# A change to a kernel

A Trainium2 kernel in raw Bass. Each change is traced through the code before it is run; then its result is given, and at the end why.

## The inputs

From the reference program:

~~~python
D_MODEL = 1024
BATCH = 1
SEQ = 128
DEPTH = 1
DEC_BATCH = 1
DEC_SEQ = 1024
PAST_LEN = 128
GRID_W = 64
MLA_HEADS = 4
MLA_NOPE = 128
MLA_ROPE = 64
MLA_QK = MLA_NOPE + MLA_ROPE
MLA_V = 128
Q_RANK = 512
KV_RANK = 256
ROPE_AXIS = MLA_ROPE // 2
ROPE_BASE = 10000.0
Q_BLOCK = 128
RET_HEADS = 4
RET_DK = 128
RET_DV = 128
RET_CHUNK = 128
IN_SIZES = (Q_RANK, KV_RANK, MLA_ROPE, RET_HEADS * RET_DK, RET_HEADS * RET_DK, RET_HEADS * RET_DV, RET_HEADS * RET_DV)
IN_DIM = Q_RANK + KV_RANK + MLA_ROPE + 2 * RET_HEADS * RET_DK + 2 * RET_HEADS * RET_DV
MIX_DIM = MLA_HEADS * MLA_V + RET_HEADS * RET_DV
PEER_HEADS = 8
PEER_QDIM = 256
PEER_HALF = PEER_QDIM // 2
N_KEYS = 128
N_EXPERTS = N_KEYS * N_KEYS
PEER_TOPK = 16
PEER_BLOCK = 128
EPS = 1e-6
kernel_name = "hybrid_mla_retention_peer_diffusion_step"
~~~

The reference program's inputs, by name, type and shape:

~~~text
x_prompt: float32 [1, 128, 1024]
x_sample: float32 [1, 1024, 1024]
c: float32 [1, 1024]
cache_ckv: float32 [1, 1, 128, 256]
cache_krope: float32 [1, 1, 128, 64]
state_ret: float32 [1, 1, 2, 4, 128, 128]
c_ctx: float32 [1024]
w_ada: float32 [1, 1024, 6144]
b_ada: float32 [1, 6144]
norm1_w: float32 [1, 1024]
w_in: float32 [1, 1024, 2880]
q_norm_w: float32 [1, 512]
w_uq: float32 [1, 512, 768]
kv_norm_w: float32 [1, 256]
w_ukv: float32 [1, 256, 1024]
q_head_norm_w: float32 [1, 192]
k_head_norm_w: float32 [1, 192]
ret_decay_logit: float32 [1, 2, 4]
ret_gn_w: float32 [1, 512]
w_out: float32 [1, 1024, 1024]
norm2_w: float32 [1, 1024]
w_pq: float32 [1, 1024, 2048]
sub_keys1: float32 [1, 128, 128]
sub_keys2: float32 [1, 128, 128]
u_table: float32 [1, 16384, 1024]
v_table: float32 [1, 16384, 1024]
~~~

## The kernel

This version passes the check below. Parts that the changes do not touch are left out, as marked.

~~~python
import itertools
import numpy as np
import concourse.bass as bass
from concourse import mybir
from contextlib import ExitStack
F32 = mybir.dt.float32
F32R = mybir.dt.float32r
U16 = mybir.dt.uint16
U32 = mybir.dt.uint32
BF16 = mybir.dt.bfloat16
F16 = mybir.dt.float16
ALU = mybir.AluOpType
# ... lines 13 to 16 left out
KD = D // P
TILES = 9
# ... lines 19 to 85 left out
        self.eng, self.sem, self.base, self.n = eng, sem, 0, 0
# ... lines 87 to 118 left out
def stage_modulation(nc, sem, m, keep, a):
    CHUNKS, ORDER = 8, (1, 0, 4, 3)
    QUARTERS, RING, DEPTH = 4, 4, 8
    UNITS, KU = QUARTERS * CHUNKS, KD // QUARTERS
# ... lines 123 to 125 left out
    sc_both, sc_upper, sel = keep.sc_both, keep.sc_upper, keep.sel
# ... lines 127 to 138 left out
    prow = m.ps("prow", [P, 2, 512])
# ... lines 140 to 144 left out
        sem(x) for x in ("sig_done", "cond_full", "sc_ready", "ada_hi_full", "ada_lo_full", "unit_done", "rows_done", "post_done"))
    mod_done = sem("mod_done")
    dve_a, act_a, lg_ready, ln_in, ln_out, rel_done = (
        sem(x) for x in ("dve_a", "act_a", "lg_ready", "ln_in", "ln_out", "rel_done"))
    ss, rms, rec, xn_full, turned, modulated_full, hi_full, lo_full = (
        sem(x) for x in ("first_ss", "first_rms", "first_rec", "first_xn", "first_turned", "first_mod", "first_hi", "first_lo"))
# ... lines 151 to 156 left out
    with nc.Block() as block:
        @block.sync
        def _(sp):
            def load(u):
                wait_count(sp, ada_lo_full, u - DEPTH + 1)
                c, q = divmod(u, QUARTERS)
# ... lines 163 to 165 left out
            for u in range(QUARTERS):
# ... lines 167 to 174 left out
            for u in range(QUARTERS, DEPTH):
# ... lines 176 to 194 left out
        def _(pe):
            def unit(u):
                (c, q), s = divmod(u, QUARTERS), u % RING
# ... lines 198 to 200 left out
                for k in range(KU):
                    kk = q * KU + k
                    nc.tensor.matmul(prow[0:4, c % 2, :], sc_both[:, kk, :], wa_hi[s][:, k, :], start=kk == 0, stop=False)
                    last = nc.tensor.matmul(prow[0:4, c % 2, :], sc_upper[:, kk, :], wa_lo[s][:, k, :], start=False, stop=kk == KD - 1)
# ... lines 205 to 211 left out
            def turn(t):
# ... lines 213 to 218 left out
            for c in range(CHUNKS):
                for q in range(QUARTERS):
                    unit(QUARTERS * c + q)
# ... lines 222 to 225 left out
                if c == 3:
                    turn(0)
                if c == 6:
                    turn(1)
            post(CHUNKS - 1)
        @block.vector
        def _(dve):
# ... lines 233 to 237 left out
            nc.vector.tensor_copy(sc_both[:, :, 0:2], scT[:])
            nc.vector.tensor_copy(sc_upper[:, :, 0:2], scT[:])
            nc.vector.tensor_sub(sc_upper[:, :, 2:4], scT[:], scT[:]).then_inc(cond_full, 1)
            dve.wait_ge(cond_full, 2)
            nc.vector.tensor_sub(sc_both[:, :, 2:4], scT[:], sc_both[:, :, 0:2].bitcast(F32)).then_inc(sc_ready, 1)
# ... lines 243 to 260 left out
            def biased(c):
                dve.wait_ge(unit_done, QUARTERS * (c + 1))
                dve.wait_ge(bias_in, 16)
                wait_count(dve, post_done, c - 2)
                nc.vector.tensor_add(mrow[c % 3], prow[0:4, c % 2, :], bias[:, at(c):at(c) + 512]).then_inc(rows_done, 1)
# ... lines 266 to 283 left out
                nc.vector.tensor_sub(keep.h_first[1][t][:], hT[:], keep.h_first[0][t][:].bitcast(F32)).then_inc(lo_full, 1)
            for c in range(CHUNKS):
                for q in range(QUARTERS):
                    residue(QUARTERS * c + q)
                    if c and q == 1:
                        biased(c - 1)
                if c == 1:
                    dve.wait_ge(rel_done, 1)
                    nc.vector.tensor_scalar(keep.dec[:, 2:4, :], keep.dec[:, 2:4, :], float(P ** -0.5), None, ALU.mult)
                if c == 2:
                    normalised(0)
                if c == 5:
                    columns_kept(0)
                    normalised(1)
                if c == 6:
                    halves(0)
            biased(CHUNKS - 1)
            halves(1)
            columns_kept(1)
        @block.scalar
        def _(act):
            act.wait_ge(small_in, 32)
            nc.scalar.activation(sig[:], cT[:], ACT.Sigmoid).then_inc(sig_done, 1)
            nc.scalar.activation(dk[:, 0, :], logit[:], ACT.Abs).then_inc(act_a, 1)
            act.wait_ge(act_a, 1)
            nc.scalar.activation(dk[:, 0, :], dk[:, 0, :], ACT.Exp, scale=-1.0).then_inc(ln_in, 1)
            act.wait_ge(ln_out, 1)
            nc.scalar.activation(dk[:, 4, :], dk[:, 1, :], ACT.Ln).then_inc(act_a, 1)
            def upper(u):
                act.wait_ge(raw_in[u % DEPTH], u // DEPTH * 16 + 16)
                wait_count(act, unit_done, u - RING + 1)
                nc.scalar.activation(wa_hi[u % RING][:], wada[u % DEPTH][:], ACT.Copy).then_inc(ada_hi_full, 1)
            def squares(t):
                act.wait_ge(x_in[t], 16)
                nc.scalar.activation(hT[:].rearrange("p k c -> p (k c)"), xt[t], ACT.Square, accum_out=st[t][:, 0:1]).then_inc(ss, 1)
                act.wait_ge(ss, t + 1)
                nc.scalar.activation(st[t][:, 1:2], st[t][:, 0:1], ACT.Sqrt, scale=1.0 / D, bias=keep.cols[:, 4:5]).then_inc(rms, 1)
            def modulated(t):
                act.wait_ge(turned, t + 1)
                act.wait_ge(mod_done, 1)
                wait_count(act, lo_full, t)
                c = 0 if t == 0 else 1
                for k in range(KD):
                    last = nc.scalar.activation(hT[:, k, :], pT[:, k, :], ACT.Identity, scale=keep.mod[:, 0, c, k:k + 1],
                                                bias=keep.mod[:, 1, c, k:k + 1])
                last.then_inc(modulated_full, 1)
            for u in range(UNITS):
                upper(u)
                if u == 3:
                    act.wait_ge(lg_ready, 1)
                    act.wait_ge(const_in, 80)
                    for n, (dirn, col) in enumerate(((0, 0), (1, 1), (0, 2), (1, 3))):
                        nc.scalar.activation(keep.dec[:, n, :], keep.log_decay[:, dirn * 4:dirn * 4 + 4], ACT.Exp, scale=keep.cols[:, col:col + 1])
                    nc.scalar.activation(keep.cdec[:], keep.log_decay[:], ACT.Exp, scale=keep.cols[:, 5:6]).then_inc(rel_done, 1)
                if u == 7:
                    squares(0)
                    squares(1)
                if u == 25:
                    modulated(0)
            modulated(1)
def stage_project(nc, sem, m, keep, a):
    CHUNKS, PARTS = IN_DIM // CHUNK, 4
    KP = KD // PARTS
    xt = [m.sb(f"xt{i}", [P, D]) for i in range(2)]
    xn = m.sb("xn", [P, D])
    hT = m.sb("hT", [P, KD, P])
    st = [m.sb(f"st{i}", [P, 3]) for i in range(2)]
    FIRST = 2
    h_hi = [*keep.h_first[0], *(m.sb(f"h_hi{t}", [P, KD, P], F32R) for t in range(FIRST, TILES))]
    h_lo = [*keep.h_first[1], *(m.sb(f"h_lo{t}", [P, KD, P], F32R) for t in range(FIRST, TILES))]
    zs = [m.sb(f"z_rows{i}", [P, CHUNK]) for i in range(3)]
    pT = m.ps("pT", [P, KD, P])
    prow, pgate = m.ps("gate_prow", [P, 2, 512]), m.ps("gate_sum", [P, 512])
    pz = [m.ps(f"pz{i}", [P, 512]) for i in range(3)]
    m_rows = m.sb("u_rows_more", [P, D])
    RING = EARLY_PIECES // 2
    as_columns = lambda x: x.rearrange("p (e k i) -> p e k i", e=4, k=PIECE)
    raws = [as_columns(x) for x in (xt[0][:], xt[1][:], xn[:], hT[:].rearrange("p k c -> p (k c)"))[0:RING]]
    flat = keep.pairsT[:].rearrange("p r t -> p (r t)")
    rows = [x.rearrange("p (f k d) -> p f k d", f=4, k=PIECE) for x in (*(flat[:, i * D:(i + 1) * D] for i in range(3)), m_rows[:])]
# ... lines 364 to 380 stand in the diff
    ss_done, rms_done, rstd_done, xn_full, T_full, mod_full, hi_full, h_full = (
        sem(x) for x in ("ss_done", "rms_done", "rstd_done", "xn_full", "T_full", "mod_full", "proj_hi_full", "h_full"))
    whi_full, w_full, z_full, z_read, ctx_in, waited = (
        sem(x) for x in ("whi_full", "w_full", "z_full", "z_read", "ctx_in", "split_waited"))
    xv = a["x"].rearrange("(t p) d -> t p d", p=P)
    w_in_v = a["w_in"].rearrange("(k p) n -> p k n", p=P)
    w_hi, w_lo = keep.w_hi, keep.w_lo
    uT = a["uT"].rearrange("(m a) p k i -> m (a p) k i", a=4).rearrange("m (x e) k i -> m x e k i", e=4)
    u_rows = keep.u_rows.rearrange("(m x f) (k d) -> m x f k d", x=P, f=4, k=KD)
    def columns(src, c, t):
        return src[(c - 1) * (EARLY_PIECES // 2) + t // 2][:, :, t % 2 * PIECE:t % 2 * PIECE + PIECE]
    def chunks(eng, body):
        body(0, 0)
        with eng.Fori(0, (CHUNKS - 1) // 2) as k:
            body(k * 2 + 1, 1)
            body(k * 2 + 2, 0)
    with nc.Block() as block:
        @block.sync
        def _(sp):
            def load(c, q):
                sp.wait_ge(w_full, c * PARTS + q - 1)
                sp.dma_start(keep.w_raw[q % 2][:], w_in_v[:, q * KP:(q + 1) * KP, bass.ds(c * CHUNK, CHUNK)]).then_inc(keep.w_in_in[q % 2], 16)
            def load_gate(u):
                c, q = divmod(u, QUARTERS)
                at = (2, 5)[c // 2] * D + c % 2 * 512
                wait_count(sp, gate_lo_full, u - RAWS + 1)
                sp.dma_start(gate_raw[u % RAWS], wv[:, q * 2:q * 2 + 2, at:at + 512]).then_inc(gate_raw_in[u % RAWS], 16)
            for t in range(FIRST, FIRST + 2):
                sp.dma_start(xt[t % 2][:], xv[t]).then_inc(x_in[t % 2], 16)
            for u in range(RAWS):
                load_gate(u)
            for q in range(2):
                load(1, q)
            for g, part in enumerate((2, 5)):
                sp.dma_start(gate_rows[:, g], a["b_ada"][part * D:(part + 1) * D].partition_broadcast(2)).then_inc(gate_bias_in, 16)
            for u in range(RAWS, GATES * QUARTERS):
                load_gate(u)
            sp.dma_start(keep.z1[:, CTX, Q_RANK:Q_RANK + KV_RANK], a["cache_ckv"]).then_inc(ctx_in, 16)
            sp.dma_start(keep.z1[:, CTX, Q_RANK + KV_RANK:Z_ATT], a["cache_krope"]).then_inc(ctx_in, 16)
            def load_keys(c, t):
                sp.wait_ge(turned, (c - 1) * EARLY_PIECES + t + 1)
                sp.dma_start(raws[t % RING], columns(uT, c, t)).then_inc(u_in[t % RING], 16)
            for q in range(2, PARTS):
                load(1, q)
            for g in range(2):
                sp.wait_ge(gate_kept, 2 * g + 2)
                sp.dma_start(keep.gate_dram[g], gate_rows[:, g]).then_inc(keep.gate_out, 16)
            sp.wait_ge(h_full, TILES)
            sp.wait_ge(keep.gate_out, 32)
            for tile, name in ((keep.kvn, "kv_norm"), (keep.wkh, "k_head_norm"), (keep.wqh, "q_head_norm")):
                sp.dma_start(tile[:], a[name].partition_broadcast(P)).then_inc(keep.norms_in, 16)
            sp.dma_start(keep.qncol[:], a["q_norm_cols"]).then_inc(keep.norms_in, 16)
            sp.dma_start(keep.w_uq, a["w_uq"].rearrange("(k p) n -> p k n", p=P)).then_inc(keep.uq_in, 16)
            with sp.Fori(1, CHUNKS - 1) as c:
                for t in range(EARLY_PIECES):
                    load_keys(c, t)
                    if t % 2 and t // 2 < PARTS:
                        load(c + 1, t // 2)
            for t in range(EARLY_PIECES):
                load_keys(CHUNKS - 1, t)
            sp.wait_ge(ctx_in, 32)
            for i in range(RING):
                sp.wait_ge(row_out[i], 16 * 2 * (CHUNKS - 1))
            for i in range(3):
                sp.wait_ge(z_out[i], 16 * 3 * (CHUNKS - 2))
        @block.gpsimd
# ... lines 447 to 454 stand in the diff
                    part, raw = slice(q * KP, (q + 1) * KP), keep.w_raw[q % 2]
                    pool.wait_ge(keep.w_in_in[q % 2], c * (PARTS // 2 * 16) + (q // 2 * 16 + 16))
                    pool.sem_inc(waited, 1)
                    nc.gpsimd.tensor_copy(w_hi[s][:, part, :], raw[:]).then_inc(whi_full, 1)
                    pool.wait_ge(whi_full, c * PARTS + q + 1)
# ... lines 460 to 471 stand in the diff
                split(k * 2 + 1, 1)
                split(k * 2 + 2, 0)
        @block.scalar
        def _(act):
            act.sem_inc(z_read, 3)
# ... lines 477 to 483 stand in the diff
            def modulated(t):
                act.wait_ge(T_full, t + 1)
                if t + 2 < TILES:
                    act.dma_start(xt[t % 2][:], xv[t + 2]).then_inc(x_in[t % 2], 16)
                wait_count(act, h_full, t)
                c = 0 if t == 0 else 1
                for k in range(KD):
# ... lines 491 to 496 stand in the diff
                nc.scalar.activation(gate_row[c % 2], prow[0:4, c % 2, :], ACT.Copy).then_inc(gate_row_full, 1)
            def evict(c, t):
                act.wait_ge(z_full, (c + 1) * TILES + t + 1)
                bank = pz[t % 3]
                if isinstance(c, int) and c < 2:
                    nc.scalar.activation(keep.z1[:, t, c * CHUNK:(c + 1) * CHUNK], bank[:, 0:CHUNK], ACT.Copy).then_inc(z_read, 1)
                    return
                if isinstance(c, int):
                    nc.scalar.activation(keep.z1[:, t, 2 * CHUNK:Z_ATT], bank[:, 0:CHUNK - CUT], ACT.Copy)
                    wait_count(act, z_out[t % 3], t // 3 * 16)
                    nc.scalar.activation(zs[t % 3][:, 0:CUT], bank[:, CHUNK - CUT:CHUNK], ACT.Copy).then_inc(z_read, 1)
                    act.wait_ge(z_read, c * TILES + t + 4)
                    act.dma_start(keep.z_dram[t][:, 0:CUT], zs[t % 3][:, 0:CUT]).then_inc(z_out[t % 3], 16)
                    return
                act.wait_ge(z_out[t % 3], c * 48 + (t // 3 * 16 - 96))
                nc.scalar.activation(zs[t % 3][:], bank[:, 0:CHUNK], ACT.Copy).then_inc(z_read, 1)
                act.wait_ge(z_read, c * TILES + t + 4)
                act.dma_start(keep.z_dram[t][:, bass.ds(c * CHUNK - Z_ATT, CHUNK)], zs[t % 3][:]).then_inc(z_out[t % 3], 16)
            def store_rows(c, t):
                act.wait_ge(turned, (c - 1) * EARLY_PIECES + (t + RING + 1))
                act.dma_start(columns(u_rows, c, t), rows[t % RING]).then_inc(row_out[t % RING], 16)
# ... lines 518 to 523 stand in the diff
                        squares(t + 1)
# ... lines 525 to 530 stand in the diff
            def late_chunk(c):
                for t in range(TILES):
                    evict(c, t)
                    if t < EARLY_PIECES:
                        store_rows(c, t)
            late_chunk(1)
            late_chunk(2)
            with act.Fori(3, CHUNKS) as c:
                late_chunk(c)
        @block.vector
        def _(dve):
            def normalised(t):
                s = t % 2
                dve.wait_ge(rms_done, t + 1)
                nc.vector.reciprocal(st[s][:, 2:3], st[s][:, 1:2]).then_inc(rstd_done, 1)
                dve.wait_ge(rstd_done, t + 1)
# ... lines 547 to 555 stand in the diff
                row = gate_rows[:, c // 2, gate_half(c)]
                nc.vector.tensor_add(row, pgate[0:2, :], row).then_inc(gate_kept, 1)
# ... lines 558 to 577 stand in the diff
            dve.sem_inc(turned, RING)
            def turn_rows(c):
                for t in range(EARLY_PIECES):
                    n, use = t % RING, (c - 1) * 2 + t // RING
                    dve.wait_ge(u_in[n], use * 16 + 16)
                    wait_count(dve, row_out[n], use * 16)
                    turned_piece(nc, rows[n], raws[n]).then_inc(turned, 1)
            turn_rows(1)
            with dve.Fori(2, CHUNKS) as c:
                turn_rows(c)
        @block.tensor
        def _(pe):
            pe.sem_inc(z_full, TILES)
            pe.sem_inc(T_full, FIRST)
            def transposed(t):
                pe.wait_ge(xn_full, t + 1)
                pe.wait_ge(mod_full, t)
                for k in range(KD):
                    last = nc.tensor.transpose(pT[:, k, :], xn[:, k * P:(k + 1) * P], keep.ident)
                last.then_inc(T_full, 1)
            def multiply(c, s, t):
                pe.wait_ge(z_read, c * TILES + t + 1)
                for k in range(KD):
                    for n, (h, w) in enumerate(((h_hi, w_hi), (h_hi, w_lo), (h_lo, w_hi))):
                        last = nc.tensor.matmul(pz[t % 3][:, 0:CHUNK], h[t][:, k, :], w[s][:, k, :], start=k == n == 0, stop=k == KD - 1 and n == 2)
                last.then_inc(z_full, 1)
            def gate_units(t):
                for u in UNITS_AT.get(t, ()):
                    c, q = divmod(u, QUARTERS)
                    pe.wait_ge(gate_lo_full, u + 1)
                    if q == 0:
# ... lines 609 to 616 stand in the diff
                    pe.wait_ge(gate_row_full, c + 1)
                    wait_count(pe, gate_kept, c)
                    nc.tensor.matmul(pgate[0:2, :], keep.sel[:, :, 0], gate_row[c % 2], start=True, stop=True).then_inc(gate_full, 1)
            def chunk(c, s):
                first = isinstance(c, int)
                pe.wait_ge(w_full, c * PARTS + PARTS)
                for t in range(TILES):
                    if first:
                        if FIRST <= t + 1 < TILES:
                            transposed(t + 1)
                        pe.wait_ge(h_full, t + 1)
                    multiply(c, s, t)
                    if first and c == 0:
                        gate_units(t)
            chunks(pe, chunk)
def stage_qkv(nc, named, m, keep, a):
    sem = lambda x: named("qkv_" + x)
    w_hi, w_lo = m.sb("uq_hi", [P, 4, HEADS * QK], F32R), m.sb("uq_lo", [P, 4, HEADS * QK], F32R)
    w_ukv = m.sb("w_ukv", [P, 2, HEADS * 2 * P])
    w_raw, qncol, kvn, wqh, wkh = keep.w_uq, keep.qncol, keep.kvn, keep.wqh, keep.wkh
    rope = m.sb("rope", [P, TILES + 1, 2, ROPE])
    st = [m.sb(f"qst{i}", [P, 8]) for i in range(4)]
    hst = [m.sb(f"hst{i}", [P, 3, 8]) for i in range(2)]
    cqT_hi, cqT_lo = ([m.sb(f"cqT_{x}{i}", [P, 4, P], F32R) for i in range(2)] for x in ("hi", "lo"))
    qs = [m.sb(f"qs{i}", [P, HEADS, QK]) for i in range(2)]
    ks = m.sb("ks", [P, HEADS, NOPE])
    k_rows, q_rows = m.sb("k_rows", [P, 2, 2, 2 * ROPE], F32R), m.sb("q_rows", [P, HEADS, 2, ROPE], F32R)
    scratch = keep.pairsT[:].rearrange("p r t -> p (r t)")
    sizes = {"q_sq": HEADS * QK, "k_sq": HEADS * NOPE, "z_sq": Q_RANK + ROPE, "ckvT": KV_RANK, "m1": HEADS * ROPE, "m2": HEADS * ROPE,
             "qr": HEADS * ROPE, "kr": HEADS * ROPE, "ckvn": KV_RANK}
    starts = dict(zip(sizes, itertools.accumulate(sizes.values(), initial=0)))
    q_sq, k_sq, z_junk, first_ckvT, m1, m2, qr, kr, ckvn = (scratch[:, starts[x]:starts[x] + sizes[x]] for x in sizes)
    ckvT = [first_ckvT.rearrange("p (a k) -> p a k", a=2), m.sb("ckvT1", [P, 2, P])[:]]
    by_head = lambda x: x.rearrange("p (h c) -> p h c", h=HEADS)
    ALL = TILES + 1
    kv_junk = keep.kn_hi[:, 0:2, CTX * P:ALL * P]
    km = keep.mix[:].rearrange("p t c -> p (t c)")[:, ALL * Z_ATT:ALL * (Z_ATT + ROPE)].rearrange("p (t c) -> p t c", c=ROPE)
    km_temps = [keep.early_v[:].rearrange("p t c -> p (t c)")[:, i * ALL * ROPE:(i + 1) * ALL * ROPE].rearrange("p (t c) -> p t c", c=ROPE)
                for i in range(3)]
    q_rest = keep.mix[:].rearrange("p t c -> p (t c)")[:, ALL * (Z_ATT + ROPE):ALL * (Z_ATT + ROPE) + HEADS * ROPE].bitcast(F32R)
    pcq = m.ps("pcq", [P, 4, P])
    pckv = m.ps("pckv", [P, 512])
    pq = m.ps("pq", [P, 2, 512])
    pkv = m.ps("pkv", [P, 2, 512])
    pf = [m.ps(f"pf{i}", [P, 4, P]) for i in range(2)]
    rope_in, ukv_in = sem("rope_in"), sem("ukv_in")
    uq_hi_full, uq_lo_full, first_turned = sem("uq_hi_full"), sem("uq_lo_full"), sem("first_turned")
    z_squares, z_rms, z_rec, ckvn_full, zT_full = (sem(x) for x in ("z_squares", "z_rms", "z_rec", "ckvn_full", "zT_full"))
    cq_hi_full, cq_lo_full, ckvT_full, q_full, kv_full = (sem(x) for x in ("cq_hi_full", "cq_lo_full", "ckvT_full", "q_full", "kv_full"))
    qs_full, ks_full, v_kept, q_squares, k_squares, q_sum, k_sum, head_sum, head_rms, head_rec = (
        sem(x) for x in ("qs_full", "ks_full", "v_kept", "q_squares", "k_squares", "q_sum", "k_sum", "head_sum", "head_rms", "head_rec"))
    k_ready, qn_done, q_turned, q_ready, kT_full, qT_full, rest_full = (
        sem(x) for x in ("k_ready", "qn_done", "q_turned", "q_ready", "kT_full", "qT_full", "rest_full"))
    kr_ready, k_split, k_rows_full, q_split, q_rows_full = (sem(x) for x in ("kr_ready", "k_split", "k_rows_full", "q_split", "q_rows_full"))
    kn_hi_kept, kn_lo_kept, k_rope_kept, qn_hi_kept, qn_lo_kept, q_rope_kept, rest_kept = (
        sem(x) for x in ("kn_hi_kept", "kn_lo_kept", "k_rope_kept", "qn_hi_kept", "qn_lo_kept", "q_rope_kept", "rest_kept"))
    q_out, zeros_full = [sem(f"q_out{i}") for i in range(2)], sem("zeros_full")
    km_done, cache_out = sem("km_done"), sem("cache_out")
    with nc.Block() as block:
        @block.sync
        def _(sp):
            sp.dma_start(rope[:], a["rope"]).then_inc(rope_in, 16)
            sp.dma_start(w_ukv[:], a["w_ukv"].rearrange("(k p) n -> p k n", p=P)).then_inc(ukv_in, 16)
            sp.dma_start(a["out"][3][0, 0], keep.z1[:, 0, Q_RANK + KV_RANK:Z_ATT]).then_inc(cache_out, 16)
            sp.wait_ge(ckvn_full, 1)
            sp.dma_start(a["out"][2][0, 0], ckvn).then_inc(cache_out, 16)
            sp.wait_ge(zeros_full, 1)
            for t in range(TILES - 2):
                for kept in (qn_hi_kept, qn_lo_kept, q_rope_kept, rest_kept):
                    sp.wait_ge(kept, t + 1)
                sp.dma_start(keep.q_dram[t], keep.q_halves[t % 2][:].bitcast(F32)).then_inc(q_out[t % 2], 16)
            sp.wait_ge(cache_out, 32)
            for i in range(2):
                sp.wait_ge(q_out[i], 16 * len(range(i, TILES - 2, 2)))
        @block.gpsimd
        def _(pool):
            def key_rows(t):
                pool.wait_ge(kr_ready, t + 1)
                four = kr.rearrange("p (a b c) -> p a b c", a=2, b=2)
                for b in range(2):
# ... lines 697 to 998 left out
def stage_attention(nc, sem, m, keep, a):
# ... lines 1000 to 1018 left out
        sem(x) for x in ("mid_full", "low_full", "last_full", "mid_kept", "low_kept", "last_kept"))
# ... lines 1020 to 1027 left out
    with nc.Block() as block:
# ... lines 1029 to 1046 left out
        def _(pe):
# ... lines 1048 to 1068 left out
            def turn(out, n, lo, hi):
# ... lines 1070 to 1083 left out
            for n in range(N):
                pe.wait_ge(p_full, n + 1)
                if whole(n):
                    wait_count(pe, mid_kept, late(n) - 1)
                    turn(ps_mid, n, 4, 8).then_inc(mid_full, 1)
                scores(n + 2, [0])
                wait_count(pe, o_read, n)
                turn(ps_low, n, 0, min(4, blocks(n))).then_inc(low_full, 1)
                scores(n + 2, [1])
                if whole(n):
                    pe.wait_ge(low_kept, n + 1)
                    turn(ps_low, n, 8, 9).then_inc(last_full, 1)
# ... lines 1096 to 1164 left out
def wait_count(eng, sem, count):
    if not isinstance(count, int) or count > 0:
        eng.wait_ge(sem, count)
def stage_retention(nc, sem, m, keep, a):
# ... lines 1169 to 1184 left out
    GATES = 4
    sg = [m.sb(f"sg{i}", [P, HV]) for i in range(GATES)]
# ... lines 1187 to 1203 left out
        sem(x) for x in ("ret_t1", "ret_a", "ret_aT", "ret_o", "ret_st", "sf_next", "gate_sig", "gate_silu"))
# ... lines 1205 to 1208 left out
        sem(x) for x in ("ret_stats", "ret_var", "ret_std", "ret_rec", "ret_on", "ret_mix", "fin_full", "st_out", "ret_mask"))
    zd = keep.z_dram
    def order(chain, early, turn):
# ... lines 1212 to 1215 left out
        turn(-1)
        for t in range(TILES):
            turn(t)
    nothing = lambda n: None
    with nc.Block() as block:
# ... lines 1221 to 1261 left out
        def _(pool):
# ... lines 1263 to 1279 left out
            def gate(t):
# ... lines 1281 to 1287 left out
                nc.gpsimd.tensor_mul(sg[t % GATES][:], sg[t % GATES][:], zt[t % SLOTS][:, 3].rearrange("p h c -> p (h c)")).then_inc(sg_full, 1)
                pool.wait_ge(sg_full, t * 2 + 1)
                nc.gpsimd.tensor_mul(sg[t % GATES][:], sg[t % GATES][:], gn[:]).then_inc(sg_full, 1)
            def turn(t):
# ... lines 1292 to 1296 left out
            order(chain, nothing, turn)
        @block.tensor
        def _(pe):
# ... lines 1300 to 1365 left out
            def turn(t):
# ... lines 1367 to 1370 left out
            order(chain, turned, turn)
            hold_clock(nc, keep, bank_a[:, 0:2, :], 13)
        @block.scalar
        def _(act):
# ... lines 1375 to 1399 left out
            def sigmoid(t):
# ... lines 1401 to 1403 left out
                wait_count(act, mix_done, t - GATES + 1)
                nc.scalar.activation(sg[t % GATES][:], zt[t % SLOTS][:, 3].rearrange("p h c -> p (h c)"), ACT.Sigmoid).then_inc(sig_full, 1)
# ... lines 1406 to 1411 left out
            def turn(t):
# ... lines 1413 to 1425 left out
            order(keep_mixed, copies, turn)
            deviation(TILES - 1)
        @block.vector
        def _(dve):
# ... lines 1430 to 1473 left out
            def turn(t):
# ... lines 1475 to 1491 left out
            def normalised(t):
# ... lines 1493 to 1503 left out
                nc.vector.tensor_mul(keep.mix[:, t, HV:2 * HV], on[:].rearrange("p h c -> p (h c)"), sg[t % GATES][:]).then_inc(mix_done, 1)
            order(chain, early, turn)
            normalised(TILES - 1)
            dve.wait_ge(mix_done, TILES)
def stage_scores(nc, sem, m, keep, a):
# ... lines 1509 to 1536 left out
    PLACES = len(wp)
# ... lines 1538 to 1543 left out
    READ = 3
    RAWS, ROWS, FIRST_PIECES = 3, 2, 9
    pieces = key_pieces()[-LATE_PIECES:]
    turned_at = lambda x: x.rearrange("p (e k c) -> p e k c", e=4, k=PIECE)
    raws = [turned_at(keep.pairsT[:].rearrange("p r t -> p (r t)")[:, i * D:(i + 1) * D]) for i in range(RAWS)]
# ... lines 1549 to 1552 left out
    u_in, row_out = [sem(f"late_keys_in{i}") for i in range(RAWS)], [sem(f"late_keys_out{i}") for i in range(ROWS)]
    turned, marks_full = sem("late_keys_turned"), sem("marks_full")
    sk_in, wp_in = sem("sk_in"), [sem(f"wp_in{i}") for i in range(PLACES)]
    wc_full, wc_read_a, wc_read_d = sem("wc_full"), sem("wc_read_a"), sem("wc_read_d")
    mx_full, mt_full, mT_full, mT_copied, po_full, x_in, x1_full, x1_out, ss, rms, rec, xn_full = (
        sem(x) for x in ("mx_full", "mt_full", "mT_full", "mT_copied", "po_full", "xt2_in", "x1_full", "x1_out", "ss2", "rms2", "rec2", "xn2_full"))
    ht_full, hs_full, h2_out, psc_full, sc_full, dve_t, e_in, e_out, pairs_full, pt_full, pairs_read, gated, idxf_full, step_full, hot_full, picked = (
        sem(x) for x in ("ht_full", "hs_full", "h2_out", "psc_full", "sc_full", "topk_dve", "e_in", "e_out",
                         "pairs_full", "pairsT_full", "pairs_read", "gated", "idxf_full", "step_full", "hot_full", "picked"))
# ... lines 1562 to 1567 left out
    GT, U_RING, ACT_RING = GROUP * P, 3, 4
# ... lines 1569 to 1576 left out
    with nc.Block() as block:
        @block.sync
        def _(sp):
            sp.dma_start(skT, a["keysT"]).then_inc(sk_in, 16)
            for g in range(G):
                wait_count(sp, wc_full, 2 * (g - PLACES + 1))
                sp.dma_start(wp[g % PLACES], wpv[g]).then_inc(wp_in[g % PLACES], 16)
# ... lines 1584 to 1612 left out
        def in_turns(eng, columns, scores, before, sort):
            before()
            def turn(t, projects=True, transposes=True, sorts=True):
# ... lines 1616 to 1619 left out
            turn(0, sorts=False)
            for t in range(1, READ):
                turn(t)
            with eng.Fori(READ, TILES - 2) as t:
                turn(t)
            turn(TILES - 2, transposes=False)
            turn(TILES - 1, projects=False, transposes=False)
            sort(TILES - 1)
        @block.gpsimd
        def _(pool):
# ... lines 1630 to 1635 left out
            def load_keys(p):
                if p < LATE_PIECES:
                    wait_count(pool, turned, p - RAWS + 1)
                    pool.dma_start(raws[p % RAWS], piece_of(uT, p)).then_inc(u_in[p % RAWS], 16)
            def store_keys(p):
                pool.wait_ge(turned, p + 1)
                pool.dma_start(piece_of(u_rows, p), rows[p % ROWS]).then_inc(row_out[p % ROWS], 16)
                load_keys(p + RAWS)
# ... lines 1644 to 1688 left out
            def before():
# ... lines 1690 to 1692 left out
                for p in range(RAWS):
# ... lines 1694 to 1706 left out
        def _(pe):
# ... lines 1708 to 1765 left out
            def before():
# ... lines 1767 to 1772 left out
                for g in range(G):
                    pe.wait_ge(wp_in[g % PLACES], 16 * (g // PLACES + 1))
                    for half in range(2):
# ... lines 1776 to 1781 left out
                        for k in range(4):
                            at = (half * 4 + k) * P
                            last = nc.tensor.matmul(bank[:, k, :], wp[g % PLACES][:, at:at + P], skT[:, g % 2, :], start=True, stop=True)
# ... lines 1785 to 1907 left out
        def _(dve):
# ... lines 1909 to 2002 left out
            def turn_keys(p):
                dve.wait_ge(u_in[p % RAWS], p // RAWS * 16 + 16)
                wait_count(dve, row_out[p % ROWS], p // ROWS * 16)
                turned_piece(nc, rows[p % ROWS], raws[p % RAWS]).then_inc(turned, 1)
# ... lines 2007 to 2043 left out
        self.nc, self.keep = nc, keep
# ... lines 2045 to 2056 left out
        nc, keep = self.nc, self.keep
# ... lines 2058 to 2085 left out
def stage_experts(nc, sem, m, keep, a):
    GT = GROUP * P
# ... lines 2088 to 2090 left out
    h_hi, h_lo = m.sb("h_hi", [P, KD, GT], F32R), m.sb("h_lo", [P, KD, GT], F32R)
# ... lines 2092 to 2129 left out
    AHEAD_AT = GROUPS * J - AHEAD
# ... lines 2131 to 2145 left out
        sem(x) for x in ("rows_used", "rows_gelu", "sums_done", "sparse_mul", "sparse_full", "sparse_out"))
# ... lines 2147 to 2150 left out
        sem(x) for x in ("h_hi_full", "h_lo_full", "uhi_full", "ulo_full", "vhi_full", "vlo_full", "a_full", "gelu_full",
                         "g_full", "ghi_full", "glo_full", "y_step", "y_tile", "y_mul", "y_full"))
# ... lines 2153 to 2158 left out
    def v_loaded(n, s):
        if not ahead(n):
            return v_in[s], used(n, s) * 16 + 16
        turn, place = divmod((n - AHEAD_AT) // 2, 2)
        return (v_in, u_in)[place][s], (AHEAD_AT // 2 + turn) * 16 + 16
# ... lines 2164 to 2172 left out
    def blocks(eng, g, pre, post, first=lambda: None, between=lambda: None, weights=lambda n, s: None, late=None, rest=lambda n: None, unroll=False, opened=False):
# ... lines 2174 to 2181 left out
        def turn(k, weighted):
# ... lines 2183 to 2193 left out
        def turns(lo, hi, weighted):
            if unroll:
                for k in range(lo, hi):
                    turn(k, weighted)
            else:
                with eng.Fori(lo, hi) as k:
                    turn(k, weighted)
# ... lines 2201 to 2203 left out
        last = J // 2 - 1 - (AHEAD // 2 + 1 if g == GROUPS - 1 else 0)
        turns(done, last, False)
        for k in range(last, J // 2 - 1):
            turn(k, False)
# ... lines 2208 to 2210 left out
    with nc.Block() as block:
        @block.sync
        def _(sp):
# ... lines 2214 to 2231 left out
            for g in range(GROUPS):
                def first():
                    if g == 0:
                        asked = 1
                        for b in range(BLOCKS):
# ... lines 2237 to 2240 left out
                            elif b in UV_BEHIND:
                                s, part = divmod(UV_BEHIND.index(b), 2)
# ... lines 2243 to 2264 left out
        def _(act):
# ... lines 2266 to 2279 left out
            def rounded_h(part):
                act.wait_ge(h_in, 16 * (H_PARTS.index(part) + 1))
                nc.scalar.activation(h_hi[:, part, :], h_lo[:, part, :].bitcast(F32), ACT.Copy).then_inc(h_hi_full, 1)
# ... lines 2283 to 2422 left out
        def _(dve):
# ... lines 2424 to 2472 left out
            def dot(part):
                j, s = divmod(part, SPARSE)
# ... lines 2475 to 2478 left out
            def weighted_sum(part):
                j, s = divmod(part, SPARSE)
# ... lines 2481 to 2506 left out
            for g in range(GROUPS):
# ... lines 2508 to 2542 left out
                if g:
                    dve.wait_ge(h_in, 16 * (len(H_PARTS) + 1))
                    dve.wait_ge(a_full, J)
                    nc.vector.tensor_copy(h_hi[:], raw).then_inc(h_hi_full, 1)
                dve.wait_ge(h_hi_full, g + len(H_PARTS))
                nc.vector.tensor_sub(h_lo[:], raw, h_hi[:].bitcast(F32)).then_inc(h_lo_full, 1)
# ... lines 2549 to 2560 left out
        def _(pe):
# ... lines 2562 to 2595 left out
            for g in range(GROUPS):
                def down(n, j, s):
# ... lines 2598 to 2601 left out
                    for k in range(KD):
                        nc.tensor.matmul(p_a[:, 0:GT], u_hi[s][:, k, :], h_hi[:, k, :], start=k == 0, stop=False)
                        nc.tensor.matmul(p_a[:, 0:GT], u_hi[s][:, k, :], h_lo[:, k, :], start=False, stop=False)
                    pe.wait_ge(ulo_full, n + 1)
                    for k in range(KD):
                        last = nc.tensor.matmul(p_a[:, 0:GT], u_lo[s][:, k, :], h_hi[:, k, :], start=False, stop=k == KD - 1)
# ... lines 2608 to 2645 left out
def build(nc, a, debug=None):
    with ExitStack() as stack:
        top = Mem(nc, stack)
        keep = Keep()
        def run(stage):
            taken = []
            def sem(name):
                taken.append(nc.alloc_semaphore(name=name))
                return taken[-1]
# ... lines 2655 to 2658 left out
        keep.grid = top.sb("grid", [P, 2, P])
        keep.ident = keep.grid[:, C_IDENT, :]
        keep.cols = top.sb("cols", [P, 6 + TOPK])
        keep.mod = top.sb("mod", [P, 4, 2, KD])
        keep.dec = top.sb("dec", [P, 4, HEADS])
        keep.cdec = top.sb("cdec", [P, 8])
        keep.log_decay = top.sb("log_decay", [P, 8])
        keep.pairsT = top.sb("pairsT", [P, 3, T])
        keep.experts, keep.dots, keep.shares = (keep.pairsT[:, r, 0:DENSE_AT].rearrange("p (s k) -> p s k", s=SPARSE) for r in range(3))
        keep.z_dram = nc.dram_tensor("z_spill", [TILES, P, Z_RET], F32).ap()
        keep.x1_dram = nc.dram_tensor("x1_spill", [TILES, P, D], F32).ap()
        keep.h2_dram = nc.dram_tensor("h2_spill", [P, KD, T], F32).ap()
        keep.w_dram = nc.dram_tensor("weights_spill", [DENSE // BLOCK, P, N_KEYS, BLOCK], F32).ap()
        keep.u_rows = nc.dram_tensor("u_rows", [N_EXPERTS, D], F32).ap()
        keep.w_in_in = [stack.enter_context(nc.semaphore(f"w_in_in{c}")) for c in range(2)]
        keep.act_dram = nc.dram_tensor("act_ahead", [AHEAD, P, GROUP * P], F32).ap()
        keep.gate_dram = nc.dram_tensor("gate_rows", [2, 2, D], F32).ap()
        keep.mix_dram = nc.dram_tensor("mix_rows", [TILES, P, D], F32).ap()
        keep.mix_out, keep.mix_last = (stack.enter_context(nc.semaphore(x)) for x in ("mix_out", "mix_last"))
        keep.q_dram = nc.dram_tensor("q_halves", [TILES - 2, P, 16, P], F32).ap()
        keep.gate_out = stack.enter_context(nc.semaphore("gate_out"))
        keep.uq_in, keep.norms_in = stack.enter_context(nc.semaphore("uq_in")), stack.enter_context(nc.semaphore("norms_in"))
        keep.w_out_in = stack.enter_context(nc.semaphore("w_out_in"))
        early = keep.pairsT[:].rearrange("p r t -> p (r t)")
        keep.kv_early = [early[:, n * 2 * HEADS * P:(n + 1) * 2 * HEADS * P].rearrange("p (a c) -> p a c", a=2) for n in range(2)]
        keep.chunk_early = early[:, 4 * HEADS * P:4 * HEADS * P + 4 * P].rearrange("p (n c) -> p n c", n=4)
        keep.state_early = early[:, 5 * HEADS * P:6 * HEADS * P]
        keep.ret_in = stack.enter_context(nc.semaphore("ret_in"))
        keep.mix = top.sb("mix", [P, TILES, D])
        keep.h_rows = keep.mix[:, 0:SPARSE]
        halves = keep.mix[:, 5:7].rearrange("p t c -> p (t c)").bitcast(F16)
        keep.index, keep.parts = (halves[:, i * 2 * DENSE:(i + 1) * 2 * DENSE].rearrange("p (r t) -> p r t", r=2) for i in range(2))
        keep.rest = keep.mix[:, 6, D // 2:D // 2 + GROUP * P]
        with ExitStack() as s1:
# ... lines 2693 to 2700 left out
            with ExitStack() as s2:
# ... lines 2702 to 2704 left out
                keep.sc_both, keep.sc_upper = m2.sb("sc_both", [P, KD, 4], F32R), m2.sb("sc_upper", [P, KD, 4], F32R)
# ... lines 2706 to 2764 left out
~~~

## The check

Each version is built for the chip and then run in the instruction-level simulator with its race detector on. The run must end, and the outputs must be finite and agree with the reference within bounds. A version can fail by a data race, a semaphore race, a deadlock, NaN or inf, wrong values, a read of memory that it has not written, or a refusal by the build. The simulator fills memory that was never written with NaN and refuses most reads of bytes that still belong to an earlier tile.

## Change 1, to the kernel above

~~~diff
--- before.py
+++ after.py
@@ -364,17 +364,17 @@
     u_in, row_out = [sem(f"rows_u_in{i}") for i in range(RING)], [sem(f"row_out{i}") for i in range(RING)]
     turned = sem("rows_turned")
     GATES, QUARTERS, RAWS = 4, 4, 4
-    UNITS_AT = {1: range(0, 3), 2: range(3, 6), 3: range(6, 9), 4: range(9, 12), 5: range(12, 14), 6: range(14, 16)}
+    PLACES, UNITS_AT = 3, {1: range(0, 3), 2: range(3, 6), 3: range(6, 9), 4: range(9, 12), 5: range(12, 15), 6: range(15, 16)}
     POSTS_AT, ROWS_AT, SUMS_AT = {3: 0, 4: 1, 5: 2, 7: 3}, {3: 0, 4: 1, 5: 2, 7: 3}, {4: 0, 5: 1, 7: 2}
     gate_raw = [keep.z1[:, 2 * i:2 * i + 2, CHUNK:CHUNK + 512] for i in range(RAWS)]
     in_halves = lambda x: x.rearrange("p (k c) -> p k c", k=2)
-    places = lambda w, h: [in_halves(w[1][:].rearrange("p k c -> p (k c)")[:, 3 * 512:5 * 512]), in_halves(h[TILES - 1][:].rearrange("p k c -> p (k c)"))]
+    places = lambda w, h: [in_halves(x) for x in (w[1][:].rearrange("p k c -> p (k c)")[:, 3 * 512:5 * 512], *(h[t][:].rearrange("p k c -> p (k c)") for t in (TILES - 1, TILES - 2)))]
     gate_hi, gate_lo = places(keep.w_hi, h_hi), places(keep.w_lo, h_lo)
     gate_row = [keep.z1[0:4, CTX, 0:512], keep.z1[0:4, TILES - 1, CHUNK:CHUNK + 512]]
     gate_rows = flat[0:2, 0:2 * D].rearrange("c (g d) -> c g d", g=2)
     gate_raw_in, gate_bias_in = [sem(f"gate_raw_in{i}") for i in range(RAWS)], sem("gate_bias_in")
-    gate_hi_full, gate_lo_full, gate_unit, gate_row_full, gate_full, gate_kept = (
-        sem(x) for x in ("gate_hi_full", "gate_lo_full", "gate_unit", "gate_row_full", "gate_full", "gate_kept"))
+    gate_hi_act, gate_hi_pool, gate_lo_full, gate_unit, gate_row_full, gate_full, gate_kept = (
+        sem(x) for x in ("gate_hi_act", "gate_hi_pool", "gate_lo_full", "gate_unit", "gate_row_full", "gate_full", "gate_kept"))
     wv = a["w_ada"].rearrange("(k p) n -> p k n", p=P)
     gate_half = lambda c: slice(c % 2 * 512, c % 2 * 512 + 512)
     x_in, z_out = [sem(f"x_in{i}") for i in range(2)], [sem(f"z_out{i}") for i in range(3)]
@@ -447,8 +447,8 @@
         def _(pool):
             def gate_upper(u):
                 pool.wait_ge(gate_raw_in[u % RAWS], u // RAWS * 16 + 16)
-                wait_count(pool, gate_unit, u - 1)
-                nc.gpsimd.tensor_copy(gate_hi[u % 2], gate_raw[u % RAWS]).then_inc(gate_hi_full, 1)
+                wait_count(pool, gate_unit, u - PLACES + 1)
+                nc.gpsimd.tensor_copy(gate_hi[u % PLACES], gate_raw[u % RAWS]).then_inc(gate_hi_pool, 1)
             def split(c, s, quarters=range(PARTS)):
                 pool.wait_ge(z_full, c * TILES)
                 for q in quarters:
@@ -460,12 +460,13 @@
                     nc.gpsimd.tensor_sub(w_lo[s][:, part, :], raw[:], w_hi[s][:, part, :].bitcast(F32)).then_inc(w_full, 1)
             pool.sem_inc(whi_full, PARTS)
             pool.sem_inc(w_full, PARTS)
-            for u in range(4):
+            for u in (1, 2):
                 gate_upper(u)
             split(1, 1, range(2))
             for u in range(4, GATES * QUARTERS):
-                gate_upper(u)
-            pool.wait_ge(gate_unit, GATES * QUARTERS - 1)
+                if u % PLACES:
+                    gate_upper(u)
+            pool.wait_ge(gate_unit, GATES * QUARTERS)
             split(1, 1, range(2, PARTS))
             split(2, 0)
             with pool.Fori(1, (CHUNKS - 1) // 2) as k:
@@ -477,7 +478,7 @@
             def squares(t):
                 s = t % 2
                 act.wait_ge(x_in[s], t // 2 * 16)
-                junk = h_hi[min(t, TILES - 2)][:].rearrange("p k c -> p (k c)")
+                junk = h_hi[min(t, TILES - 3)][:].rearrange("p k c -> p (k c)")
                 nc.scalar.activation(junk, xt[s][:], ACT.Square, accum_out=st[s][:, 0:1]).then_inc(ss_done, 1)
                 act.wait_ge(ss_done, t + 1)
                 nc.scalar.activation(st[s][:, 1:2], st[s][:, 0:1], ACT.Sqrt, scale=1.0 / D, bias=keep.cols[:, 4:5]).then_inc(rms_done, 1)
@@ -491,6 +492,10 @@
                     last = nc.scalar.activation(hT[:, k, :], pT[:, k, :], ACT.Identity, scale=keep.mod[:, 0, c, k:k + 1],
                                                 bias=keep.mod[:, 1, c, k:k + 1])
                 last.then_inc(mod_full, 1)
+            def gate_upper(u):
+                act.wait_ge(gate_raw_in[u % RAWS], u // RAWS * 16 + 16)
+                wait_count(act, gate_unit, u - PLACES + 1)
+                nc.scalar.activation(gate_hi[u % PLACES], gate_raw[u % RAWS], ACT.Copy).then_inc(gate_hi_act, 1)
             def gate_row_kept(c):
                 act.wait_ge(gate_unit, QUARTERS * (c + 1))
                 wait_count(act, gate_full, c - 1)
@@ -518,6 +523,7 @@
             for full in (ss_done, rms_done, mod_full):
                 act.sem_inc(full, FIRST)
             squares(FIRST)
+            gate_upper(0)
             for t in range(TILES):
                 if t >= FIRST:
                     if t + 1 < TILES:
@@ -525,6 +531,8 @@
                     modulated(t)
                 if t:
                     evict(0, t - 1)
+                if t in range(FIRST, 7):
+                    gate_upper(PLACES * (t - 1))
                 if t in ROWS_AT:
                     gate_row_kept(ROWS_AT[t])
             evict(0, TILES - 1)
@@ -547,9 +555,13 @@
                 wait_count(dve, T_full, t)
                 nc.vector.tensor_scalar(xn[:], xt[s][:], st[s][:, 2:3], None, ALU.mult).then_inc(xn_full, 1)
             def gate_lower(u):
-                dve.wait_ge(gate_hi_full, u + 1)
-                wait_count(dve, gate_unit, u - 1)
-                nc.vector.tensor_sub(gate_lo[u % 2], gate_raw[u % RAWS], gate_hi[u % 2].bitcast(F32)).then_inc(gate_lo_full, 1)
+                turn, place = divmod(u, PLACES)
+                if place:
+                    dve.wait_ge(gate_hi_pool, turn * 2 + place)
+                else:
+                    dve.wait_ge(gate_hi_act, turn + 1)
+                wait_count(dve, gate_unit, u - PLACES + 1)
+                nc.vector.tensor_sub(gate_lo[place], gate_raw[u % RAWS], gate_hi[place].bitcast(F32)).then_inc(gate_lo_full, 1)
             def gate_summed(c):
                 dve.wait_ge(gate_bias_in, 32)
                 dve.wait_ge(gate_full, c + 1)
@@ -558,20 +570,21 @@
             for full in (rstd_done, xn_full, hi_full, h_full):
                 dve.sem_inc(full, FIRST)
             normalised(FIRST)
-            for u in UNITS_AT[1][0:2]:
-                gate_lower(u)
+            gate_lower(0)
             for t in range(FIRST, TILES):
                 if t + 1 < TILES:
                     normalised(t + 1)
+                if t == FIRST:
+                    gate_lower(1)
+                    gate_lower(2)
                 dve.wait_ge(mod_full, t + 1)
-                if t == TILES - 1:
-                    dve.wait_ge(gate_unit, GATES * QUARTERS)
+                if t >= TILES - 2:
+                    dve.wait_ge(gate_unit, GATES * QUARTERS - 1)
                 nc.vector.tensor_copy(h_hi[t][:], hT[:]).then_inc(hi_full, 1)
                 dve.wait_ge(hi_full, t + 1)
                 nc.vector.tensor_sub(h_lo[t][:], hT[:], h_hi[t][:].bitcast(F32)).then_inc(h_full, 1)
-                if t in UNITS_AT:
-                    for u in ([UNITS_AT[1][2]] if t == FIRST else []) + [*UNITS_AT[t]]:
-                        gate_lower(u)
+                for u in UNITS_AT.get(t, ()):
+                    gate_lower(u)
                 if t in SUMS_AT:
                     gate_summed(SUMS_AT[t])
             gate_summed(GATES - 1)
@@ -609,8 +622,8 @@
                         wait_count(pe, gate_row_full, c - 1)
                     for k in range(2):
                         kk = q * 2 + k
-                        nc.tensor.matmul(prow[0:4, c % 2, :], keep.sc_both[:, kk, :], gate_hi[u % 2][:, k, :], start=kk == 0, stop=False)
-                        last = nc.tensor.matmul(prow[0:4, c % 2, :], keep.sc_upper[:, kk, :], gate_lo[u % 2][:, k, :], start=False, stop=kk == KD - 1)
+                        nc.tensor.matmul(prow[0:4, c % 2, :], keep.sc_both[:, kk, :], gate_hi[u % PLACES][:, k, :], start=kk == 0, stop=False)
+                        last = nc.tensor.matmul(prow[0:4, c % 2, :], keep.sc_upper[:, kk, :], gate_lo[u % PLACES][:, k, :], start=False, stop=kk == KD - 1)
                     last.then_inc(gate_unit, 1)
                 if t in POSTS_AT:
                     c = POSTS_AT[t]
~~~

### Trace

1. The hunks, in order.
 - Setup: `PLACES` = 3, and `UNITS_AT` moves units 14 and 15. `places` gains a third buffer pair, `h_hi[7]`/`h_lo[7]`, beside a part of `w[1]` and `h[8]`. `gate_hi_full` becomes `gate_hi_act` and `gate_hi_pool`.
 - Pool: `gate_upper` uses slot u % 3 and signals `gate_hi_pool`. It runs only for units with u % 3 != 0, and its final wait goes from 15 to 16.
 - Scalar: the `squares` junk becomes `h_hi[min(t, TILES - 3)]`. A new `gate_upper` writes slot 0 for u = 0, then u = 3(t-1) at t = 2..6.
 - Vector: `gate_lower` picks its semaphore by slot. Units 0, 1 and 2 move. The `gate_unit` wait becomes 15 and covers t = 7 and t = 8.
 - Tensor: the operands are indexed u % 3.

2. Slots and sizes. IN_DIM is 512 + 256 + 64 + 2048 = 2880. `Z_ATT` is 832, the raw slice `CHUNK:CHUNK + 512` lies in z1's 832 columns, and `chunks` needs an odd count, so CHUNK = 320 and CHUNKS = 9 fit. `w[1]` then holds 8*320 = 2560 elements. Slot 0 is 1536..2560, inside quarters 2 and 3 (1280..2560). `split(1, 1, range(2))` writes only 0..1280. Slots 1 and 2 are [P, 1024] tiles viewed as [P, 2, 512], which matches the raw view.

3. Are the semaphore counts right? Pool issues units 1, 2, 4, 5, 7, 8, 10, 11, 13, 14. Unit 4 has turn 1, place 1, so the Vector engine waits for 3, and unit 4 is the third Pool unit. Unit 14 has turn 4, place 2 and waits for 10, which is the tenth. Scalar issues 0, 3, 6, 9, 12, 15; unit 15 waits for `gate_hi_act` 6, the sixth. Each of the two semaphores has a single incrementing engine, so no foreign increment can meet a wait.

4. Is slot reuse ordered? Unit u waits for `gate_unit` >= u - 2, which means unit u-3 (the same slot) has been multiplied. Unit 3 waits for 1, unit 9 for 7, unit 15 for 13. The Vector wait is the same. `gate_unit` is incremented by the last matmul of a unit, and matmuls complete in program order, so the earlier reads are done.

5. Do the final waits cover the new slots? The last user of slot 2 is unit 14, and of slot 1 unit 13. Vector's `if t >= TILES - 2` waits for `gate_unit` 15, units 0..14, before writing `h_hi[7]` or `h_hi[8]`. Unit 15 is in slot 0, which is not an h tile. Pool waits for 16 before `split(1, 1, range(2, PARTS))` writes w[1]. Both thresholds hold.

6. Can the engines block each other?
 - First trip: Vector's `gate_lower(0)` needs Scalar's `gate_upper(0)`, queued after `squares(2)`, and a raw load with no prior wait. `gate_lower(1)` and `(2)` need Pool's first two units, also unblocked.
 - At t = 2 Scalar's `gate_upper(3)` needs unit 0, issued by the Tensor engine after multiply(0, 0, 1), which `evict(0, 1)` already awaited.
 - Middle, t = 4: `gate_upper(9)` needs `gate_unit` 7, unit 6, after multiply 3; its lower part comes at Vector t = 3.
 - Last: `gate_upper(15)` needs unit 12, issued after multiply 5, whose lower part is at Vector t = 5.
 - At Vector t = 7, 15 units belong to Tensor t <= 5. The raw loads wait for `gate_lo_full` u - 3, which trails them.
 
 No cycle appears in the printed lines.

7. Operand legality: ScalarE Copy from SBUF raw to the F32R SBUF slot has the same form as `upper` in the modulation stage. The Tensor operands keep their shapes.

8. The junk target. `junk = h_hi[min(t, TILES - 3)]` gives `h_hi[6]` for t = 6, 7 and 8. Scalar's loop calls `squares(t + 1)` before `modulated(t)`. At t = 5 `squares(6)` writes h_hi[6]; at t = 6 `squares(7)` does, before `modulated(6)`. Vector's final write of h_hi[6] is at t = 6 after `dve.wait_ge(mod_full, t + 1)`, 7, which `modulated(6)` supplies. So both of those come before the real data, on a semaphore.

9. Does `squares(8)` also come before it? It is issued in Scalar's trip t = 7, after `modulated(6)`, `evict(0, 5)` and `gate_upper(15)`. It also depends on `x_in[0]` >= 64, whose load of tile 8 is issued inside `modulated(6)`. Meanwhile `modulated(6)` has released Vector's `tensor_copy(h_hi[6][:], hT[:])`. So the scratch write of [P, 1024] squares goes to a tile whose lasting contents are being formed at that time.

10. Might some wait put `squares(8)` in order with that copy? Its own wait is only `x_in[0]`. Earlier on Scalar, `evict(0, 5)` waits for `z_full` 15, multiply(0, 0, 5), which needs `h_full` 6 (tiles up to 5). `gate_upper(15)` waits for `gate_unit` 13, unit 12, lowered in Vector's t = 5 trip. `modulated(7)` waits for `h_full` 7, yet it comes after `squares(8)`. Vector's `normalised(8)` waits on `rms_done` from `squares(8)`, but it stands after the copy in t = 6 and orders nothing before it. `ROWS_AT` has no entry for 6. No line orders the two writes.

11. The consequence reaches readers too. Vector's `tensor_sub(h_lo[6], hT, h_hi[6])` and the Tensor engine's `multiply(0, 0, 6)` read h_hi[6] with no order against `squares(8)`. The passing code wrote h_hi[7] there, still unused until `modulated(7)`, so the same position was safe. If the squares land last, h_hi[6] holds squared x for all later chunks, and z for tile 6 is wrong. The race itself exists on every schedule.

12. Weighing. Counts, slot reuse, thresholds and progress close. The remaining fault is `squares(8)` against the copy, subtraction and matmuls on h_hi[6]: ScalarE against VectorE and TensorE in SBUF. A race detector should meet it before any comparison of values; wrong values are the second outcome. The forecast is a data race.

Verdict before the run: it fails with a data race (chance of passing: 3 in 100).

### Result

The version failed with a data race.

~~~text
RaceCondition: Single-core race (core 0)
WRITE(h_hi6) without proper synchronization with prior op READ(h_hi6) which is DVE instruction #111, but this WRITE is only synchronized with DVE instructions through #104.
Prior Instruction I-1662 : DVE TensorTensor wait:S[proj_hi_full]>=7 out=[dt.float32r@h_lo6_set:[[1024, 128], [1, 1024]]] in=[dt.float32@hT_set:[[1024, 128], [1, 1024]], dt.float32@h_hi6_set:[[1024, 128], [1, 1024]]] op=AluOpType.subtract  update:S[h_full]++1
Current Instruction I-1210 : ACT Activation wait:S[x_in0]>=64 out=[dt.float32r@h_hi6_set:[[1024, 128], [1, 1024]], dt.float32@st0_set:[[3, 128], [1, 1]]] in=[dt.float32@xt0_set:[[1024, 128], [1, 1024]], 0, 1, 0] func=ActivationFunctionType.Square  update:S[ss_done]++1
~~~

## Trying a fix

Steps 8 to 11 found this: I-1210, waiting for `x_in0` 64, is `squares(8)`; I-1662, waiting for `proj_hi_full` 7, is tile 6's subtraction, DVE #111, beyond the ordered #104. `squares(8)` needs scratch that is free: `h_hi[7]`, once unit 14 has been multiplied.

~~~diff
--- before.py
+++ after.py
@@ -479,5 +479,7 @@
                 s = t % 2
                 act.wait_ge(x_in[s], t // 2 * 16)
-                junk = h_hi[min(t, TILES - 3)][:].rearrange("p k c -> p (k c)")
+                if t == TILES - 1:
+                    act.wait_ge(gate_unit, GATES * QUARTERS - 1)
+                junk = h_hi[t if t < TILES - 2 else t - 1][:].rearrange("p k c -> p (k c)")
                 nc.scalar.activation(junk, xt[s][:], ACT.Square, accum_out=st[s][:, 0:1]).then_inc(ss_done, 1)
                 act.wait_ge(ss_done, t + 1)
~~~

`squares(7)` keeps `h_hi[6]`, before `modulated(6)`. `squares(8)` takes `h_hi[7]` after `gate_unit` 15, so slot 2's Pool write, Vector read and matmuls precede it, and `modulated(7)` releases the real copy later. The new wait could stall, but unit 14 needs only Scalar's trip 5, and unit 15 is not counted. No space is added. A fault hidden behind the first message remains the main doubt. Chance of passing: 90 in 100.

The patched version passed the check.

The pass confirms that `squares(8)` may use `h_hi[7]` once `gate_unit` has reached 15, and that this wait does not deadlock; the patched version was not run on a chip. The patch cures the fault. The wait is no longer than slot 2 needs, since its last user is unit 14. It gives up the freedom of `squares(8)` to start ahead of that unit's matmuls; the three places and the split of the units stay.

## Why change 1 failed

The rule comes from the code: a scratch write must be ordered against every other access to the same bytes, and between engines that takes a semaphore. Before the change, `min(t, TILES - 2)` put the last squares in `h_hi[7]`, ahead of its lasting data and not yet a gate slot. The Trainium skill's big-picture page says engines run independently and unsynchronised access is a real hazard, so a chip could corrupt tile 6 (not run).

The trace in hindsight. The forecast was right, and by the real cause. Steps 8 to 10 decided it, and their waits recount as stated.

Two statements of step 1 are false, without weight in the verdict. It says that `UNITS_AT` moves units 14 and 15, but only unit 14 moves, from entry 6 to entry 5. It also says that units 0, 1 and 2 move on Vector, but `gate_lower(0)` stays directly after `normalised(FIRST)`; units 1 and 2 move.

Step 2 inferred CHUNK = 320, whose definition is left out, and the verdict does not need it. The patched version keeps the slots, counts and waits of steps 3 to 6, so its pass settles those doubts for the simulator. The wrong values that step 11 foresaw for tile 6 were not shown, because the run stopped at the race.

To carry over. When a change moves scratch writes to another tile, take each scratch write and check that, wherever the engines differ, a semaphore orders it after every use of the tile's earlier contents and before the tile's lasting write and the readers of that write.
